# A change to a kernel

A Trainium2 kernel in raw Bass. Each change is traced through the code before it is run; then its result is given, and at the end why.

## The inputs

From the reference program:

~~~python
D_MODEL = 1024
BATCH = 1
SEQ = 1024
DEPTH = 1
D_MIX = D_MODEL
D_CONV = D_MIX // 2
CONV_GROUPS = 8
CONV_WIDTH = 31
D_HGRN = D_MIX - D_CONV
HGRN_HEADS = 4
HGRN_HEAD_DIM = D_HGRN // HGRN_HEADS
HGRN_CHUNK = 64
D_IN = 2 * D_CONV + 4 * D_HGRN
PEER_HEADS = 8
PEER_KEY_DIM = 256
PEER_N_KEYS = 128
PEER_N_EXPERTS = PEER_N_KEYS * PEER_N_KEYS
PEER_TOPK = 16
PEER_BLOCK = 128
EPS = 1e-6
kernel_name = "hybrid_conv_hgrn2_peer_block"
_drawn_inputs = setup_inputs
def setup_inputs(seed: int = 0) -> dict:
    key = jax.random.key(seed)
    ks = jax.random.split(key, 16)
    f32 = jnp.float32
    nrm = lambda k, shp, sc: jax.random.normal(k, shp, f32) * sc
    return {
        "x": jax.random.normal(ks[0], (BATCH, SEQ, D_MODEL), f32),
        "norm_mix_g": 1.0 + nrm(ks[1], (DEPTH, D_MODEL), 0.02),
        "w_in": nrm(ks[2], (DEPTH, D_MODEL, D_IN), D_MODEL ** -0.5),
        "conv_w": nrm(ks[3], (DEPTH, CONV_WIDTH, D_CONV), CONV_WIDTH ** -0.5),
        "conv_b": nrm(ks[4], (DEPTH, D_CONV), 0.02),
        "conv_norm_g": 1.0 + nrm(ks[5], (DEPTH, D_CONV), 0.02),
        "conv_norm_b": nrm(ks[6], (DEPTH, D_CONV), 0.02),
        "hgrn_lb_logits": nrm(ks[7], (DEPTH + 1, D_HGRN), 0.1),
        "hgrn_norm_g": 1.0 + nrm(ks[8], (DEPTH, D_HGRN), 0.02),
        "w_out": nrm(ks[9], (DEPTH, D_MIX, D_MODEL), D_MIX ** -0.5),
        "norm_ffn_g": 1.0 + nrm(ks[10], (DEPTH, D_MODEL), 0.02),
        "peer_w_query": nrm(ks[11], (DEPTH, D_MODEL, PEER_HEADS * PEER_KEY_DIM), D_MODEL ** -0.5),
        "peer_sub_keys": nrm(ks[12], (DEPTH, PEER_HEADS, 2, PEER_N_KEYS, PEER_KEY_DIM // 2),
                             (PEER_KEY_DIM // 2) ** -0.5),
        "peer_u": nrm(ks[13], (DEPTH, PEER_N_EXPERTS, D_MODEL), D_MODEL ** -0.5),
        "peer_v": nrm(ks[14], (DEPTH, PEER_N_EXPERTS, D_MODEL), 0.5),
        "final_norm_g": 1.0 + nrm(ks[15], (D_MODEL,), 0.02),
    }
def setup_inputs(seed=0):
    import zlib
    import numpy as np
    out = dict(_drawn_inputs(seed))
    spreads = {}
    factors = {}
    for name, (base, spread) in spreads.items():
        noise = np.random.default_rng([zlib.crc32(name.encode()), seed]).standard_normal(out[name].shape)
        drawn = base * np.exp(spread * noise) if base else spread * noise
        out[name] = __import__('jax').numpy.asarray(drawn.astype(out[name].dtype))
    for name, factor in factors.items():
        out[name] = (out[name] * factor).astype(out[name].dtype)
    return out
~~~

## The kernel

This version passes the check below. Parts that the changes do not touch are left out, as marked.

~~~python
from contextlib import ExitStack
import concourse.bass as bass
from concourse import mybir
from concourse.bass import IndirectOffsetOnAxis, ds
P = 128
T = 1024
D = 1024
TB = T // P
KC = D // P
HALF = 512
NH = T // HALF
CG = 4
# ... lines 13 to 30 left out
NSTAT = 16
# ... lines 32 to 87 left out
class NormSplit:
    def __init__(self, done, turn, src, scaled, small, psum, banks, ident, gain, xh, xl):
        self.first = TB * turn
        self.src, self.scaled, self.psum, self.banks = src, scaled, psum, banks
        self.ident, self.gain, self.xh, self.xl = ident, gain, xh, xl
        self.ss, self.ms, self.rms, self.rstd = (small[:, TB * i:TB * (i + 1)] for i in range(4))
# ... lines 94 to 96 left out
    def signals(sems):
        return [sems(f"norm_{n}") for n in ("sq", "ms", "rms", "rstd", "scaled", "tp", "hi", "lo")]
# ... lines 99 to 107 left out
    def root(self, act, t):
        act.wait_ge(self.ms_done, self.first + t + 1)
        act.activation(self.rms[:, t:t + 1], self.ms[:, t:t + 1], ACT.Sqrt).then_inc(self.rms_done, 1)
# ... lines 111 to 120 left out
    def scale(self, dve, t):
        dve.wait_ge(self.rms_done, self.first + t + 1)
        dve.reciprocal(self.rstd[:, t:t + 1], self.rms[:, t:t + 1]).then_inc(self.rstd_done, 1)
        dve.wait_ge(self.rstd_done, self.first + t + 1)
        dve.scalar_tensor_tensor(out=self.scaled[:, t % 3, :], in0=self.src[:, t, :], scalar=self.rstd[:, t:t + 1],
# ... lines 126 to 187 left out
def hybrid_block(nc, x, const_f, const_b, const_m, const_e, params, mix_g, ffn_g, w_stream, w_v, w_out, w_q,
                 keys, u_t, u_rows, v_t, final_g, out, gates, acts, normed):
    top = ExitStack()
    with top:
# ... lines 192 to 195 left out
        psum = top.enter_context(nc.psum_tensor("psum", [P, 8, HALF], F32))
        cf = sb(top, "cf", [P, 3 * P + TOPK], F32)
        ident, group_mean, stat = cf[:, 0:P], cf[:, P:2 * P], cf[:, 2 * P:3 * P]
# ... lines 199 to 223 left out
        with ExitStack() as outer:
            region_k = sb(outer, "region_k", [P, 8, T], F32)
            region_w = sb(outer, "region_w", [P, 8, T], F32)
            with ExitStack() as ctx:
                shared = mixer(nc, ctx, sb, sems, psum, region_x, region_y, region_k, region_w, ident, group_mean,
                               stat, const_b, const_m, param, lbs, ring_in, w_stream, w_v, w_out, acts)
                project_out(nc, ctx, sb, sems, norms, psum, region_x, region_y, region_k, region_w, shared, param, const_e,
                            acts, ident, stat, x, x_in, gain_in, const_in, ffn_g, small, normed, ring_q, w_q)
# ... lines 232 to 275 left out
def mixer(nc, ctx, sb, sems, psum, region_x, y, region_k, region_w, ident, group_mean, stat, const_b, const_m,
# ... lines 277 to 318 left out
    with nc.Block() as blk:
        @blk.sync
        def _(sp):
# ... lines 322 to 335 left out
            def put(j):
                sp.wait_ge(wo_lo, j + 1)
                sp.dma_start(stash[j, :, 0:HALF], wo_h[:, j % 2, :].bitcast(F32)).then_inc(wo_out[j % 2], 16)
                sp.dma_start(stash[KC + j, :, 0:HALF], wo_l[:, j % 2, :].bitcast(F32)).then_inc(wo_out[j % 2], 16)
# ... lines 340 to 353 left out
        def _(pe):
            begin(pe, proj)
            def turns(first, end, before_v, skip=0):
                with pe.Fori(first, end) as turn:
                    for s in range(2):
                        pe.wait_ge(w_lo, BASE + item(turn, s, before_v) + 1)
                        for h in range(NH):
                            b = 2 * s + h
                            cols = slice(h * HALF, (h + 1) * HALF)
# ... lines 363 to 383 left out
        def _(act):
# ... lines 385 to 387 left out
            def slices(turn, first, body, ahead, before_v, skip=0):
                for s in range(2):
                    for h in range(NH):
# ... lines 391 to 396 left out
            def forget(ps, c, h):
                act.activation(logf[:, ds(c, 1), h * HALF:(h + 1) * HALF], ps, ACT.Sigmoid, scale=BACK)
                return act.activation(key[:, ds(c, 1), h * HALF:(h + 1) * HALF], ps, ACT.Sigmoid, scale=-BACK)
            def gate(ps, c, h):
                return act.activation(glu[:, ds(c, 1), PAD + h * HALF:PAD + (h + 1) * HALF], ps, ACT.Sigmoid,
                                      scale=BACK)
            def silu_to(buf):
                return lambda ps, c, h: act.activation(buf[:, ds(c, 1), h * HALF:(h + 1) * HALF], ps, ACT.Silu,
# ... lines 405 to 466 left out
        def _(dve):
# ... lines 468 to 481 left out
            def gated(pair, s):
                turn = AS[pair]
                for h in range(NH):
# ... lines 485 to 487 left out
                    a = glu[:, 2 * pair + s, PAD + h * HALF:PAD + (h + 1) * HALF]
# ... lines 489 to 493 left out
            def taps(pair, start, end):
                first = pair * 2 * TAPS
                with dve.Fori(start, end) as tap:
# ... lines 497 to 547 left out
    def gate_half(n):
        c, h = divmod(n, NH)
        return G[0] + c // 2, c % 2, c, slice(h * HALF, (h + 1) * HALF)
    def unit(buf, n):
        c, h = divmod(n, NH)
        return buf[:, c, h * HALF:(h + 1) * HALF]
# ... lines 554 to 564 left out
    with nc.Block() as blk:
# ... lines 566 to 626 left out
        def _(act):
# ... lines 628 to 663 left out
            for n in range(TB):
# ... lines 665 to 668 left out
                if n in (NH, 2 * NH):
                    ring.high(act, n // NH - 1, first_g + 1)
# ... lines 671 to 673 left out
        def _(pool):
            begin(pool, [k_mul])
            ring.low(pool, 0, item(G[0], 0, False))
            for n in range(TB):
# ... lines 678 to 693 left out
                if n in (NH, 2 * NH):
                    s = n // NH - 1
# ... lines 696 to 698 left out
        def _(pe):
            begin(pe, [sc_mm, kt_mm, u_mm, o_mm])
            pe.wait_ge(init, BASE + 1)
            def gate_part(n, first, end):
# ... lines 703 to 707 left out
                for k in range(first, end):
# ... lines 709 to 713 left out
                if end == KC:
# ... lines 715 to 731 left out
                    last.then_inc(sc_mm, 1)
                    if l < G_FIRST:
                        gate_part(n, l, l + 1)
                pe.wait_ge(k_mul, BASE + n * (LV + 2) + (LV + 2))
                pe.wait_ge(kt_ok, BASE + n)
                for hh in range(CG):
                    last = pe.transpose(bank(2)[:, hh, :], k_end[:, hh, :], ident)
                last.then_inc(kt_mm, 1)
                pe.wait_ge(kt_ok, BASE + n + 1)
                pe.wait_ge(s_ok, BASE + 2 * n)
                for c in range(2):
                    r = slice(c * CHUNK, (c + 1) * CHUNK)
                    for hh in range(CG):
                        last = pe.matmul(bank(3 + c)[:, hh, :], k_end_t[r, hh, :], v_blk[r, hh, :],
                                         start=True, stop=True)
                    last.then_inc(u_mm, 1)
                pe.wait_ge(sc_ok, BASE + n * (LV + 1) + (LV + 1))
                pe.matmul(psum[:, C_BANK, :], group_mean, unit(y, n), start=True, stop=True).then_inc(c_mm, 1)
                pe.wait_ge(o_ok, BASE + n)
                for hh in range(CG):
                    pe.matmul(bank(5)[:, hh, :], v_blk[:, hh, :], att[:, hh, :], start=(hh == 0), stop=False,
                              skip_group_check=True)
                pe.wait_ge(q_mul, BASE + n * (LV + 1) + (LV + 1))
                for c in range(2):
                    if c == 1:
                        gate_part(n, G_FIRST, KC)
                    pe.wait_ge(s_ok, BASE + 2 * n + c)
                    for hh in range(CG):
                        last = pe.matmul(bank(5)[:, hh, c * CHUNK:(c + 1) * CHUNK], state[c][:, hh, :],
                                         q_beg[:, hh, c * CHUNK:(c + 1) * CHUNK], start=False,
                                         stop=(c == 1), skip_group_check=True)
                    last.then_inc(o_mm, 1)
    return glu, gte, hg_flat, spare, hgrn_gain, wo_in
def project_out(nc, ctx, sb, sems, norms, psum, region_x, y, region_k, region_w, shared, param, const_e, stash, ident, stat,
                x, x_in, gain_in, const_in, ffn_g, small, normed, ring, w_q):
    glu, gte, hg_flat, spare, hgrn_gain, wo_in = shared
    h_acc = region_x
    xh, xl = halves(y)
    yh, yl = halves(region_k)
    oh, ol = halves(region_w)
    sq_hgrn, sq_conv = region_k[:, 0:CG, :], region_k[:, CG:2 * CG, :]
    scaled = hg_flat[:, :].rearrange("p (s n) -> p s n", s=3)
    gain = spare[:, :]
    spread = glu[0:NSTAT, 0, 0:2 * CG * P].rearrange("p (c n) -> p c n", n=P)
    rstd = glu[0:NSTAT, 1, 0:T]
    (stat_mm, root_ok, rstd_ok, spread_mm, scaled_ok, gated_ok, gate_ok, silu_ok, hi_ok, low_dve, low_pool, o_mm,
     h_ok, normed_out) = (sems(f"po_{n}") for n in (
         "stat_mm", "root", "rstd", "spread_mm", "scaled", "gated", "gate", "silu", "hi", "low_dve", "low_pool",
         "mm", "h_ok", "normed_out"))
    n = NormSplit(norms, 1, h_acc, scaled, small, psum, (0, 1, 2, 3), ident, gain, xh, xl)
    ORDER = [*range(CG, 2 * CG), *range(CG)]
    UNITS = [(c, h) for h in range(NH) for c in ORDER]
    PER_HALF = len(ORDER)
    def at(buf, unit):
        c, h = unit
        return buf[:, c, h * HALF:(h + 1) * HALF]
    def squares(c, h):
        if c >= CG:
            return at(sq_hgrn, (c - CG, h))
        u = NH * c + h
        return sq_conv[:, :, u * P:(u + 1) * P]
    def place(i):
        return sum(c >= CG for c, _ in UNITS[:i]), sum(c < CG for c, _ in UNITS[:i])
    with nc.Block() as blk:
        @blk.sync
        def _(sp):
            sp.dma_start(glu[0:NSTAT, 0, 0:2 * CG * P], const_e).then_inc(const_in, 16)
            for half in range(2):
                k = slice(half * KC // 2, (half + 1) * KC // 2)
                for i, (part, first) in enumerate(((oh, 0), (ol, KC))):
                    sp.dma_start(part[:, k, :].bitcast(F32), stash[first + k.start:first + k.stop, :, 0:HALF].rearrange(
                        "j p n -> p j n")).then_inc(wo_in[i], 16)
            for i in range(TB // 2):
                load_pair(sp, h_acc, x, x_in, i)
                if i == 0:
                    sp.dma_start(gain, ffn_g).then_inc(gain_in, 16)
            ring.first_load(sp, w_q)
            for t in range(GATHERED):
                sp.wait_ge(n.scaled_done, n.first + t + 1)
                sp.dma_start(normed[t, :, :], scaled[:, t, :]).then_inc(normed_out, 16)
# ... lines 812 to 822 stand in the diff
                    pe.wait_ge(rstd_ok, h + 1)
                    if i >= 4:
# ... lines 825 to 833 stand in the diff
                half = t // (TB // NH)
                rows = slice(t * P, (t + 1) * P)
                pe.wait_ge(low_dve, (half + 1) * CG)
                pe.wait_ge(low_pool, (half + 1) * CG)
                for h in range(2):
# ... lines 839 to 844 stand in the diff
                        pe.matmul(a, yh[:, k, rows], oh[:, k, cols], start=(k == 0), stop=False)
                        pe.matmul(a, yh[:, k, rows], ol[:, k, cols], start=False, stop=False)
                        last = pe.matmul(a, yl[:, k, rows], oh[:, k, cols], start=False, stop=(k == KC - 1))
                    last.then_inc(o_mm, 1)
                    if t == 0:
                        spreads(PER_HALF + 4 * h, PER_HALF + 4 * h + 4)
                if t == 1:
                    pe.wait_ge(scaled_ok, len(UNITS))
                if t >= 1:
                    n.transpose(pe, t - 1)
            n.transpose(pe, TB - 1)
        @blk.scalar
        def _(act):
            g, b = param("conv_g"), param("conv_nb")
            def high(i):
                c, h = UNITS[i]
                hgrn, conv_units = place(i)
                if c >= CG:
                    act.wait_ge(gated_ok, hgrn + 1)
                else:
                    act.wait_ge(silu_ok, conv_units + 1)
                act.activation(at(yh, (c, h)), at(y, (c, h)), ACT.Copy,
                               scale=1.0 if c >= CG else XS).then_inc(hi_ok, 1)
            def shape(i):
                c, h = UNITS[i]
                if c < CG:
                    act.wait_ge(scaled_ok, i + 1)
                    act.activation(at(y, (c, h)), at(y, (c, h)), ACT.Silu, scale=g[:, c:c + 1],
# ... lines 873 to 884 stand in the diff
                        high(i - 1)
                high(first + PER_HALF - 1)
            ring.first_high(act)
            for t in range(TB):
                act.wait_ge(h_ok, 2 * t + 2)
                if t == 3:
                    act.wait_ge(normed_out, 16 * GATHERED)
                n.square(act, t)
                n.root(act, t)
                if t == 1:
                    act.wait_ge(low_dve, NH * CG)
                    act.wait_ge(low_pool, NH * CG)
                if t >= 1:
                    n.high(act, t - 1)
            n.high(act, TB - 1)
        @blk.vector
        def _(dve):
            def gate(i):
                c, h = UNITS[i]
                if c >= CG:
                    dve.wait_ge(scaled_ok, i + 1)
                    dve.wait_ge(gate_ok, h * CG + c - CG + 1)
                    dve.scalar_tensor_tensor(out=at(y, (c, h)), in0=at(y, (c, h)),
                                             scalar=hgrn_gain[:, c - CG:c - CG + 1], in1=at(gte, (c - CG, h)),
                                             op0=ALU.mult, op1=ALU.mult).then_inc(gated_ok, 1)
            def low(i):
                if UNITS[i][0] < CG:
                    dve.wait_ge(hi_ok, i + 1)
                    dve.scalar_tensor_tensor(out=at(yl, UNITS[i]), in0=at(y, UNITS[i]), scalar=XS,
                                             in1=at(yh, UNITS[i]), op0=ALU.mult, op1=ALU.subtract).then_inc(
                                                 low_dve, 1)
            for h in range(NH):
                dve.wait_ge(root_ok, h + 1)
                a = rstd[:, h * HALF:(h + 1) * HALF]
                dve.reciprocal(a, a).then_inc(rstd_ok, 1)
                first, end = h * PER_HALF, (h + 1) * PER_HALF
                for i in range(first, end):
                    dve.wait_ge(spread_mm, i + 1)
                    dve.tensor_tensor(at(y, UNITS[i]), at(y, UNITS[i]), psum[:, i % 4, :],
                                      ALU.mult).then_inc(scaled_ok, 1)
                    if i > first:
                        gate(i - 1)
                    if i >= first + 3:
                        low(i - 3)
                for i in range(end - 3, end):
                    low(i)
            for t in range(TB):
                dve.wait_ge(x_in[t // 2], 32)
                for h in range(2):
                    i = 2 * t + h
                    dve.wait_ge(o_mm, i + 1)
                    a = h_acc[:, t, h * HALF:(h + 1) * HALF]
                    dve.scalar_tensor_tensor(out=a, in0=psum[:, 4 + i % 4, :], scalar=BACK, in1=a, op0=ALU.mult,
                                             op1=ALU.add).then_inc(h_ok, 1)
                n.mean(dve, t)
                if t == 0:
                    dve.wait_ge(gain_in, 32)
                n.scale(dve, t)
                if t >= 1:
                    n.low(dve, t - 1)
            n.low(dve, TB - 1)
        @blk.gpsimd
        def _(pool):
            for i, unit in enumerate(UNITS):
                if unit[0] >= CG:
                    pool.wait_ge(hi_ok, i + 1)
                    pool.tensor_tensor(at(yl, unit), at(y, unit), at(yh, unit), ALU.subtract).then_inc(low_pool, 1)
            ring.first_low(pool)
def queries(nc, ctx, sb, sems, psum, xh, xl, ring, w_q, next_ring, u_t, keys, scores):
    wh, wl, w_lo = ring.wh, ring.wl, ring.w_lo
    qt = sb(ctx, "qt", [P, 2, T], F32)
    kt = sb(ctx, "kt", [P, HP, NK], F32)
    k_in = sems("keys_in")
    q_mm, q_ok, s_mm, s_ok = (sems(f"qu_{n}") for n in ("q_mm", "q_ok", "s_mm", "s_ok"))
    PAIRS = HP // 2
    with nc.Block() as blk:
        @blk.sync
        def _(sp):
            sp.dma_start(kt[:, :, :], keys).then_inc(k_in, 16)
            with sp.Fori(1, PAIRS) as pair:
# ... lines 965 to 970 left out
        def _(pe):
            begin(pe, [q_mm, s_mm], FOUR)
            with pe.Fori(0, PAIRS) as pair:
                for s in range(2):
                    pe.wait_ge(w_lo, FOUR + 2 * pair + s + 1)
                    for h in range(NH):
                        b = 2 * s + h
                        cols = slice(h * HALF, (h + 1) * HALF)
# ... lines 979 to 986 left out
                for s in range(2):
                    for h in range(NH):
# ... lines 989 to 992 left out
                        for j in range(4):
                            last = pe.matmul(psum[:, 4 + b, j * P:(j + 1) * P],
                                             qt[:, s, h * HALF + j * P:h * HALF + (j + 1) * P],
# ... lines 996 to 999 left out
        def _(act):
            begin(act, [q_ok], FOUR)
            def body(pair, next_high):
                for s in range(2):
                    for h in range(NH):
# ... lines 1005 to 1007 left out
                        act.activation(qt[:, s, h * HALF:(h + 1) * HALF], psum[:, b, :], ACT.Copy,
# ... lines 1009 to 1020 left out
        def _(dve):
            begin(dve, [s_ok], FOUR)
            with dve.Fori(0, PAIRS) as pair:
                for s in range(2):
                    for h in range(NH):
# ... lines 1026 to 1033 left out
def select_and_activate(nc, ctx, sb, sems, psum, scores, ident, iota16, const_b, xh, xl, ring, u_t, gates, acts, rows,
# ... lines 1035 to 1108 left out
    def slots(eng, pick, spread, between=None, unroll=None, few=None, last=None):
        for j in range(PICK):
            pick(j, j % 2, 0, j)
        for start, end, body in (((1, TB, pick),) if few is None else (
                (1, FEW_TURNS, few), (FEW_TURNS, ALL_TURNS, pick))):
            with eng.Fori(start, end) as n:
# ... lines 1115 to 1145 left out
    with nc.Block() as blk:
# ... lines 1147 to 1318 left out
        def _(dve):
# ... lines 1320 to 1340 left out
            def search(n, groups):
# ... lines 1342 to 1370 left out
                for first, end, width, at in ((0, WIDE, TOPK, 0), (WIDE, TOPK, NARROW, WIDE * TOPK)):
                    shape = [P, HEADS, end - first, width]
                    last = dve.tensor_tensor(
                        cand[:, :, at:at + (end - first) * width].rearrange("p h (a b) -> p h a b", b=width),
                        a[:, :, first:end, :].to_broadcast(shape), two[:, :, 1:2, 0:width].to_broadcast(shape), ALU.add)
# ... lines 1376 to 1470 left out
def combine(nc, ctx, sb, sems, psum, h_acc, region_y, buffers, u_rows, v_t, normed, rows, row_gate, dot,
# ... lines 1472 to 1490 left out
    CHUNKS_U, CHUNKS_V = ((0, 3), (3, 6), (6, 8), (8, 10)), ((0, 3), (3, 6), (6, 9), (9, 11))
# ... lines 1492 to 1510 left out
    ss, rms, rstd = (small[:, TB * i:TB * (i + 1)] for i in range(3))
# ... lines 1512 to 1539 left out
    with nc.Block() as blk:
# ... lines 1541 to 1561 left out
        def _(pe):
            def body(g, par, half, of_u):
                pe.wait_ge(v_lo, CPG * g + CPG)
                pe.wait_ge(w_lo, CPG * g + CPG)
                for o in range(O):
                    rows, cols = slice((o // 2) * P, (o // 2 + 1) * P), slice((o % 2) * HALF, (o % 2 + 1) * HALF)
# ... lines 1568 to 1578 left out
        def _(act):
# ... lines 1580 to 1593 left out
            for i, t in enumerate(TILES):
# ... lines 1595 to 1601 left out
                act.activation(rms[:, t:t + 1], ss[:, t:t + 1], ACT.Sqrt, scale=1.0 / D,
                               bias=EPS).then_inc(rms_ok, 1)
        @blk.gpsimd
        def _(pool):
            def body(g, par, half, of_u):
# ... lines 1607 to 1632 left out
                def gather(i):
                    start, end = (CHUNKS_U if of_u else CHUNKS_V)[i]
                    if not is_first(g):
                        ahead = min(end, N_U) if at_switch(g) else end
                        after(pool, row_used, used(g - 1, of_u or at_switch(g)) + ahead)
                        pool.tensor_tensor(spare[:, 2 + i:3 + i], zero[:, :], zero[:, :], ALU.add)
                    for j in range(start, end):
# ... lines 1640 to 1669 left out
        def _(dve):
# ... lines 1671 to 1695 left out
            def finish(i):
                t = TILES[i]
                dve.wait_ge(rms_ok, i + 1)
                dve.reciprocal(rstd[:, t:t + 1], rms[:, t:t + 1]).then_inc(rs_ok, 1)
                dve.wait_ge(rs_ok, i + 1)
                dve.scalar_tensor_tensor(out=h_acc[:, t, :], in0=total(t), scalar=rstd[:, t:t + 1],
# ... lines 1702 to 1749 left out
def _layout(i):
# ... lines 1751 to 1755 left out
    belongs = np.zeros((NSTAT, 2 * CG, P), f)
# ... lines 1757 to 1760 left out
    size = np.full((NSTAT, 1, 1), GROUP, f)
    size[2 * CG:] = P
    stat = (belongs / size).transpose(2, 1, 0).reshape(P, 2 * CG * NSTAT)
# ... lines 1764 to 1776 left out
    w_v = w_in[:, :, 4].reshape(KC // 2, 2, P, HALF).transpose(0, 2, 1, 3).reshape(KC // 2, P, D)
# ... lines 1778 to 1782 left out
    return {
        "x": c(np.asarray(i["x"]).reshape(T, D)),
        "const_f": c(np.concatenate([eye, groups, stat, iota16], axis=1)),
        "const_b": c(np.concatenate([iota, restart], axis=1)),
        "const_m": c(np.concatenate(masks, axis=1).astype(np.int32)),
        "const_e": c(belongs.reshape(NSTAT, 2 * CG * P)),
# ... lines 1789 to 1816 left out
~~~

## The check

Each version is built for the chip and then run in the instruction-level simulator with its race detector on. The run must end, and the outputs must be finite and agree with the reference within bounds. A version can fail by a data race, a semaphore race, a deadlock, NaN or inf, wrong values, a read of memory that it has not written, or a refusal by the build. The simulator fills memory that was never written with NaN and refuses most reads of bytes that still belong to an earlier tile.

## Change 1, to the kernel above

~~~diff
--- before.py
+++ after.py
@@ -812,11 +812,12 @@
             sp.wait_ge(normed_out, 16 * GATHERED)
         @blk.tensor
         def _(pe):
-            for h in range(NH):
-                for c in range(2 * CG):
-                    last = pe.matmul(psum[0:NSTAT, 4 + h, :], stat[:, c * NSTAT:(c + 1) * NSTAT], squares(c, h),
+            def stats(h, start, end):
+                for c in range(start, end):
+                    last = pe.matmul(psum[0:NSTAT, 6 + h, :], stat[:, c * NSTAT:(c + 1) * NSTAT], squares(c, h),
                                      start=(c == 0), stop=(c == 2 * CG - 1))
-                last.then_inc(stat_mm, 1)
+                if end == 2 * CG:
+                    last.then_inc(stat_mm, 1)
             def spreads(start, end):
                 for i in range(start, end):
                     c, h = UNITS[i]
@@ -825,9 +826,12 @@
                         pe.wait_ge(scaled_ok, i - 3)
                     pe.matmul(psum[:, i % 4, :], spread[:, c, :], rstd[:, h * HALF:(h + 1) * HALF], start=True,
                               stop=True).then_inc(spread_mm, 1)
+            stats(0, 0, 2 * CG)
+            stats(1, 0, CG + 1)
             pe.wait_ge(const_in, 48)
-            spreads(0, PER_HALF)
-            pe.wait_ge(root_ok, NH)
+            spreads(0, 4)
+            stats(1, CG + 1, 2 * CG)
+            spreads(4, PER_HALF)
             for i in range(2):
                 pe.wait_ge(wo_in[i], 16 * (KC // 2) + 16 * 2)
             for t in range(TB):
@@ -839,6 +843,8 @@
                     i = 2 * t + h
                     cols = slice(h * HALF, (h + 1) * HALF)
                     a = psum[:, 4 + i % 4, :]
+                    if i == 2:
+                        pe.wait_ge(root_ok, NH)
                     if i >= 4:
                         pe.wait_ge(h_ok, i - 3)
                     for k in range(KC):
@@ -873,12 +879,12 @@
                                    bias=b[:, c:c + 1]).then_inc(silu_ok, 1)
             for h in range(NH):
                 act.wait_ge(stat_mm, h + 1)
-                act.activation(rstd[:, h * HALF:(h + 1) * HALF], psum[0:NSTAT, 4 + h, :], ACT.Sqrt,
+                act.activation(rstd[:, h * HALF:(h + 1) * HALF], psum[0:NSTAT, 6 + h, :], ACT.Sqrt,
                                bias=EPS).then_inc(root_ok, 1)
-            for h in range(NH):
                 first = h * PER_HALF
                 for c in range(CG):
                     act.activation(at(gte, (c, h)), at(gte, (c, h)), ACT.Silu).then_inc(gate_ok, 1)
+                act.wait_ge(stat_mm, NH)
                 for i in range(first, first + PER_HALF):
                     shape(i)
                     if i > first:
~~~

### Trace

1. The diff, hunk by hunk.
   - PE, first hunk: the stats loop becomes `stats(h, start, end)`. Output moves from bank `4 + h` to `6 + h`, and `stat_mm` rises only when `end == 2 * CG`.
   - PE, second hunk: the order becomes stats(0,0,8), stats(1,0,5), the `const_in` wait, spreads(0,4), stats(1,5,8), spreads(4,8). `pe.wait_ge(root_ok, NH)` leaves this place.
   - PE, third hunk: the same `root_ok` wait returns inside the tile loop at `i == 2`.
   - ACT: the Sqrt reads bank `6 + h`. The two `for h` loops become one, so root 1 follows all of half 0. `act.wait_ge(stat_mm, NH)` is added before the shape/high loop.

2. The constants: CG = 4, NH = 2, `ORDER` = 4,5,6,7,0,1,2,3 and PER_HALF = 8. Units 0–7 belong to h=0 and units 8–15 to h=1; in each half the first four are hgrn and the last four conv.

3. Banks of the stats. stats(0) writes bank 6 and stats(1) writes bank 7, on partitions 0–15. `spreads` writes banks `i % 4` = 0..3. The output tiles use `4 + i % 4`: i=0 bank 4, i=1 bank 5, i=2 bank 6, i=3 bank 7. `NormSplit` is built with `(0, 1, 2, 3)`. So the stats share banks only with output tiles i=2, 3, 6, 7 and so on.

4. Is the h=1 accumulation broken by the four spread matmuls inserted at c=5? The group starts at c=0 with `start=True` on bank 7, and c=5,6,7 continue with start False. Between them spreads 0–3 issue `start=True` on banks 0, 1, 2, 3. The Trainium skill's PSUM page states that a first matmul clears written bits only over its own 2 KiB bank and the quadrants it writes. Bank 7 keeps its bits, and c=5 adds. At c=7 `stop` is set and `end == 8`, so `stat_mm` becomes 2. Matmuls complete in program order on TensorE, so that increment covers c=0..4 as well. stats(1,0,5) has end 5 and increments nothing, so ACT's `stat_mm` wait for 2 cannot be met by a partial sum.

5. Can ACT's Sqrt collide with PE? Sqrt 0 waits `stat_mm` 1 and reads bank 6 while PE may write bank 7: a different bank. Sqrt 1 reads bank 7 after `stat_mm` 2, while PE may write banks 0–3, 4 or 5. Output tile i=2 overwrites bank 6, and i=3 bank 7; `if i == 2: pe.wait_ge(root_ok, NH)` stands before those matmuls, and PE issues i=3 after it. `root_ok` is raised only by the two Sqrts, so 2 means both reads ended. It holds even earlier: spread 8 waits `rstd_ok` 2, which DVE raises after waiting `root_ok` 2. Tiles i=0 and 1 go to banks 4 and 5, which nobody in this block uses before, so the removed early wait leaves nothing exposed there.

6. Are the squares still intact when PE reads the delayed ones? stats(1,5,8) reads `sq_hgrn` rows 1–3, columns 512–1023 of `region_k`. `yh, yl = halves(region_k)` overlay the squares. Writers of yh/yl: ACT `high`, DVE `low`, Pool. ACT's first `high` comes after `act.wait_ge(stat_mm, NH)`, hence after c=7 has completed. Pool's first write waits `hi_ok` 1. DVE's first real `low` is unit 4, which waits `hi_ok` 5. All three are therefore ordered behind the last stats matmul.
   What else runs early? The gate Silu writes `gte` in place, DVE's scaling and gating write y (`region_y`), the Sqrt and reciprocal write `rstd` in `glu`, and DMA writes `glu`, `region_w`, `region_x`, `gain` and the ring's buffer. None is written as a view of `region_k`. `gte` and the squares already hold live data together at block entry, so they cannot share bytes. Closed.

7. Does the added ACT wait close a cycle? ACT: `stat_mm` 1, Sqrt 0, four gate Silus (`gate_ok` 4), then the wait for `stat_mm` 2. PE must pass spreads(0,4): it needs `const_in` 48 and `rstd_ok` 1, the latter from DVE after `root_ok` 1, already raised. For i<4 there is no `scaled_ok` wait. PE then issues stats(1,5,8), `stat_mm` 2, and ACT goes on. No need of PE here depends on `hi_ok`.

8. Half 0 on DVE. Unit 0 waits `spread_mm` 1 and raises `scaled_ok` 1; at i=1 gate(0) needs `gate_ok` 1, raised before ACT's wait. Units 2 and 3 follow the same way. PE spread 4 waits `scaled_ok` 1, spread 7 waits 4: all reachable. At i=7 low(4) waits `hi_ok` 5; ACT reaches high(4) after shape(5), which needs `scaled_ok` 6, raised at i=5. The tail low(5..7) needs `hi_ok` 8, and ACT gives it by high(7) before it enters h=1.

9. Half 1. ACT passes `stat_mm` 2, does Sqrt 1, `root_ok` 2. DVE, after its half-0 lows, takes `root_ok` 2 and raises `rstd_ok` 2. PE meanwhile runs t=0: `low_dve` 4 and `low_pool` 4 come from half 0 alone, tile i=0 finishes, then spreads(8,12): i=8 waits `rstd_ok` 2 and `scaled_ok` 5. Next tile i=1, spreads(12,16) with `scaled_ok` 9 at i=12. DVE raises 9 after spread 8. At t=1 `i == 2` finds `root_ok` already 2, then `scaled_ok` 16 before the transpose. ACT's h=1 gates raise `gate_ok` 5–8 ahead of gate(8..11). No cycle appears.

10. Data for half 1: Sqrt 1 writes `rstd` columns 512–1023 while PE may still read columns 0–511 for spreads 4–7; disjoint. The h=1 Silus touch the h=1 columns of `gte`, DVE's half-0 gates the others. Semaphores `stat_mm` and `root_ok` have one incrementing engine each, counts 1 then 2, no clear shown in this block.

11. Banks 6 and 7 at block entry: stats write them as soon as the block starts. The squares are likewise read there with no wait, so the `nc.Block` boundary already has to order the mixer's work before this point; the mixer's bank use is partly left out, but it sits before that same boundary.

12. Operands are legal: PE output to PSUM with 512 fp32 columns in one bank, ACT reading PSUM. Weighing up: the riskiest new access is the late read of h=1 squares under the yh/yl overlay, closed by `act.wait_ge(stat_mm, NH)`; the bank 6/7 reuse is closed by `root_ok` at `i == 2`. The forecast is that the version passes.

Verdict before the run: it passes the check (chance of passing: 92 in 100).

### Result

The version passed the check. It also gave the right result on a Trainium2 chip.

## Why change 1 passed

A near version failed with a data race:

~~~text
RaceCondition: Single-core race (core 0)
WRITE(region_k) without proper synchronization with prior op READ(region_k) which is PE instruction #1653, but this WRITE is only synchronized with PE instructions through #1650.
Prior Instruction I-3265 :  PE Matmult out=[dt.float32@psum_set+3584:[[4096, 16], [1, 512]]] in=[dt.float32@region_k_set+4224:[[8192, 128], [1024, 4], [1, 128]], dt.float32@cf_set+256:[[400, 128], [1, 16]]] start_tensor_calc=True stop_tensor_calc=False tile_size=(128, 32) tile_position=(0, 0) 
[cut]
~~~

From that version to this one:

~~~diff
--- before.py
+++ after.py
@@ -813,9 +813,10 @@
         @blk.tensor
         def _(pe):
-            def stats(h):
-                for c in range(2 * CG):
+            def stats(h, start, end):
+                for c in range(start, end):
                     last = pe.matmul(psum[0:NSTAT, 6 + h, :], stat[:, c * NSTAT:(c + 1) * NSTAT], squares(c, h),
                                      start=(c == 0), stop=(c == 2 * CG - 1))
-                last.then_inc(stat_mm, 1)
+                if end == 2 * CG:
+                    last.then_inc(stat_mm, 1)
             def spreads(start, end):
                 for i in range(start, end):
@@ -826,8 +827,9 @@
                     pe.matmul(psum[:, i % 4, :], spread[:, c, :], rstd[:, h * HALF:(h + 1) * HALF], start=True,
                               stop=True).then_inc(spread_mm, 1)
-            stats(0)
+            stats(0, 0, 2 * CG)
+            stats(1, 0, CG + 1)
             pe.wait_ge(const_in, 48)
             spreads(0, 4)
-            stats(1)
+            stats(1, CG + 1, 2 * CG)
             spreads(4, PER_HALF)
             for i in range(2):
@@ -883,4 +885,5 @@
                 for c in range(CG):
                     act.activation(at(gte, (c, h)), at(gte, (c, h)), ACT.Silu).then_inc(gate_ok, 1)
+                act.wait_ge(stat_mm, NH)
                 for i in range(first, first + PER_HALF):
                     shape(i)
~~~

The delicate place is the late read of the h=1 squares. `squares(c, h)` reads `region_k`, and `yh, yl = halves(region_k)` are written over it by ACT's `high`, Pool's subtract and DVE's `low`. The rule, from the code and the message, is that a writer must be ordered behind the reading matmul itself, not merely behind an earlier PE instruction.

The near version ran all of `stats(1)` after `spreads(0, 4)`. The reported read goes to PSUM word 3584, which is bank 7, from `region_k` word 4224, which is 4096 + 128: `sq_conv` with u = 1, so c=0, h=1, its first matmul. The writes followed PE only through the chain `spread_mm`, `scaled_ok`, `gated_ok`, which reaches spreads issued before that read; the message says PE was covered only through #1650, with the read at #1653. The writer is cut off; likely it is Pool's subtract.

Now `stats(1, 0, CG + 1)` puts the c=0 read ahead of every spread. `act.wait_ge(stat_mm, NH)` covers c=5 to 7, because `stat_mm` reaches 2 only at `end == 2 * CG`. Pool waits for `hi_ok` 1 and DVE's first `low` for `hi_ok` 5, so both follow ACT. PE reaches that increment without any `hi_ok`, so no cycle arises. Which of the two edits suffices alone was not run.

The trace in hindsight. The forecast was right. Step 6 decided it, asking whether the squares survive until the delayed reads and closing it with `act.wait_ge(stat_mm, NH)`, then carrying the order to Pool and DVE through `hi_ok`. Step 7 showed that this wait closes no cycle: spreads 0 to 3 take no `scaled_ok` wait. Recounted, steps 5 and 10 overstate what PE may still be doing at Sqrt 1: `shape(7)` has waited for `scaled_ok` 8 by then, so spreads 0 to 7 are over, and tile i=1 stands behind spread 8, which waits for `rstd_ok` 2; PE can be writing only bank 4, and the slip is on the safe side. Two steps leaned on left-out lines: step 6 for where `glu` lies relative to `region_k`, and step 11 for what the mixer leaves in banks 6 and 7 at the block boundary. The pass settles both for the simulator's race detector, and the chip gave the right result too.

To carry over. When matmuls that read a buffer are moved later past instructions whose semaphores release writers of an overlaying view, check that every such writer waits, directly or through a chain, on an increment carried by the last moved matmul, by a later one, or by a drain behind them.
